# A change to a kernel

A Trainium2 kernel in Tile for eight cores. Each change is traced through the code before it is run; then its result is given, and at the end why.

## The inputs

From the reference program:

~~~python
D_MODEL = 1024
BATCH = 1
SEQ = 512
DEPTH = 2
HEAD_DIM = 64
ROPE_THETA = 10000.0
NORM_EPS = 1e-6
NEG_INF = -1e30
Q_BLOCK = 128
A_HEADS = 8
A_TOPK_MAX = 256
IDX_HEADS = 8
IDX_DIM = HEAD_DIM
B_HEADS = 4
B_VDIM = 2 * HEAD_DIM
SUBLN_EPS = 1e-5
C_HEADS = D_MODEL // HEAD_DIM
C_PATTERNS = ((128, 1), (512, 4), (2048, 16))
D_FF = ((8 * D_MODEL // 3 + 127) // 128) * 128
PLE_DIM = 256
N_EVEN = (DEPTH + 1) // 2
N_ODD = DEPTH // 2
EVEN_SPLITS = (
    A_HEADS * HEAD_DIM,
    HEAD_DIM,
    HEAD_DIM,
    IDX_HEADS * IDX_DIM,
    IDX_DIM,
    IDX_HEADS,
    2 * B_HEADS * HEAD_DIM,
    2 * B_HEADS * HEAD_DIM,
    B_HEADS * B_VDIM,
)
EVEN_IN = sum(EVEN_SPLITS)
EVEN_MIX_WIDTH = A_HEADS * HEAD_DIM + B_HEADS * B_VDIM
kernel_name = "hybrid_dsa_diff_dilated_macaron"
f32 = jnp.float32
_drawn_inputs = setup_float32
def setup_float32(seed: int = 0) -> dict:
    key = jax.random.key(0)
    ks = iter(jax.random.split(key, 32))
    def w(shape, fan_in):
        return jax.random.normal(next(ks), shape, f32) * (fan_in ** -0.5)
    def gain(shape):
        return 1.0 + 0.02 * jax.random.normal(next(ks), shape, f32)
    return {
        "x": jax.random.normal(next(ks), (BATCH, SEQ, D_MODEL), f32),
        "p": jax.random.normal(next(ks), (DEPTH, BATCH, SEQ, PLE_DIM), f32),
        "norm_ffn_a": gain((DEPTH, D_MODEL)),
        "ffn_a_wg": w((DEPTH, D_MODEL, D_FF), D_MODEL),
        "ffn_a_wu": w((DEPTH, D_MODEL, D_FF), D_MODEL),
        "ffn_a_wd": w((DEPTH, D_FF, D_MODEL), D_FF),
        "norm_mix": gain((DEPTH, D_MODEL)),
        "norm_ffn_b": gain((DEPTH, D_MODEL)),
        "ffn_b_wg": w((DEPTH, D_MODEL, D_FF), D_MODEL),
        "ffn_b_wu": w((DEPTH, D_MODEL, D_FF), D_MODEL),
        "ffn_b_wd": w((DEPTH, D_FF, D_MODEL), D_FF),
        "norm_ple": gain((DEPTH, D_MODEL)),
        "ple_gate": w((DEPTH, D_MODEL, D_MODEL), D_MODEL),
        "ple_proj": w((DEPTH, PLE_DIM, D_MODEL), PLE_DIM),
        "even_w_in": w((N_EVEN, D_MODEL, EVEN_IN), D_MODEL),
        "even_w_out": w((N_EVEN, EVEN_MIX_WIDTH, D_MODEL), EVEN_MIX_WIDTH),
        "diff_lambda_q1": 0.1 * jax.random.normal(next(ks), (N_EVEN, HEAD_DIM), f32),
        "diff_lambda_k1": 0.1 * jax.random.normal(next(ks), (N_EVEN, HEAD_DIM), f32),
        "diff_lambda_q2": 0.1 * jax.random.normal(next(ks), (N_EVEN, HEAD_DIM), f32),
        "diff_lambda_k2": 0.1 * jax.random.normal(next(ks), (N_EVEN, HEAD_DIM), f32),
        "diff_subln": gain((N_EVEN, B_VDIM)),
        "odd_w_in": w((N_ODD, D_MODEL, 3 * C_HEADS * HEAD_DIM), D_MODEL),
        "odd_w_out": w((N_ODD, C_HEADS * HEAD_DIM, D_MODEL), C_HEADS * HEAD_DIM),
        "final_norm": gain((D_MODEL,)),
    }
def setup_float32(seed=0):
    import zlib
    import numpy as np
    out = dict(_drawn_inputs(seed))
    spreads = {}
    factors = {'norm_ffn_a': 4.137,
     'norm_mix': 2.679,
     'norm_ffn_b': 6.581,
     'norm_ple': 64.0,
     'diff_subln': 19.969,
     'final_norm': 8.476}
    for name, (base, spread) in spreads.items():
        noise = np.random.default_rng([zlib.crc32(name.encode()), seed]).standard_normal(out[name].shape)
        drawn = base * np.exp(spread * noise) if base else spread * noise
        out[name] = __import__('jax').numpy.asarray(drawn.astype(out[name].dtype))
    for name, factor in factors.items():
        out[name] = (out[name] * factor).astype(out[name].dtype)
    return out
def setup_inputs():
    return {k: jnp.asarray(v).astype(jnp.bfloat16) for k, v in setup_float32(0).items()}
~~~

## The kernel

This version passes the check below. Parts that the changes do not touch are left out, as marked.

~~~python
import contextlib
import numpy as np
import ml_dtypes
from concourse import mybir
import concourse.bass as bass
F32 = mybir.dt.float32
F16 = mybir.dt.float16
BF16 = mybir.dt.bfloat16
ACT = mybir.ActivationFunctionType
ALU = mybir.AluOpType
AX = mybir.AxisListType
CORES = ("core_a", "core_b", "hbm")
T, D, NS, TC, G, C = 512, 1024, 2, 32, 4, 256
SK = 256
FF = 352
MW = [128, 128, 96]
NEG = -1e30
G8 = [list(range(8))]
LAMBDA_INIT = 0.8 - 0.6 * 1.0
LOADS = (
    ("fa0", 11.0, None),
    ("in0.0", 6.9, None),
# ... lines 23 to 37 left out
    def __init__(self, gen, clock, prio):
        self.gen, self.clock, self.prio = gen, clock, prio
        self.weight = self.need = self.cost = self.val = self.ret = None
        self.blocked = self.done = False
        self.waiters = []
def drive(roots, res, loads, fill):
# ... lines 44 to 53 left out
    def start(t):
        return t.clock if t.cost is None else max(t.clock, free.get(t.cost[0], 0.0))
    def rank(t):
        bulk = t.cost is not None and t.cost[2] == 0.0
        return start(t), bulk, bulk and t is not last, t.prio, t.clock
    while tasks:
# ... lines 60 to 69 left out
        if t.need is not None:
            k, n, waited = t.need
            res[k] -= n
            t.clock = max(t.clock, freed[k]) if waited else t.clock
            t.need = None
        elif t.cost is not None:
# ... lines 76 to 97 left out
        elif k == "join":
# ... lines 99 to 101 left out
            else:
                n.waiters.append(t)
                t.blocked = True
        elif k == "get":
# ... lines 106 to 115 left out
        elif k == "used":
            used.setdefault(req[1], []).append(t.clock)
        else:
            t.cost = req
def input_shard_spec():
    return {
        "ffn_a_wg": (None, None, CORES),
        "ffn_a_wu": (None, None, CORES),
        "ffn_a_wd": (None, CORES, None),
        "ffn_b_wg": (None, None, CORES),
        "ffn_b_wu": (None, None, CORES),
        "ffn_b_wd": (None, CORES, None),
    }
def _tables():
    bf = ml_dtypes.bfloat16
    inv = 1.0 / (10000.0 ** (np.arange(0, 64, 2, dtype=np.float32) / np.float32(64)))
    ang = np.arange(T, dtype=np.float32)[:, None] * inv[None, :].astype(np.float32)
    c, s = np.cos(ang), np.sin(ang)
    cc = np.concatenate([c, c], 1).reshape(NS, 8, TC, 64)
    ss = np.concatenate([-s, s], 1).reshape(NS, 8, TC, 64)
    rope = np.zeros((8, 4, TC, NS, 2, 64), np.float32)
    for cg in range(4):
        f = 0.125 if cg % 2 == 0 else 1.0
        rope[:, cg, :, :, 0] = cc.transpose(1, 2, 0, 3) * f
        rope[:, cg, :, :, 1] = ss.transpose(1, 2, 0, 3) * f
    i = np.arange(T)[:, None]
    j = np.arange(T)[None, :]
    causal = j <= i
    cnt = (causal & (i - j <= 128)).astype(np.float64) + (causal & (i % 4 == j % 4)) + (causal & (i % 16 == j % 16))
    m0 = np.where(causal, 0.0, NEG)
    m1 = np.where(cnt > 0, np.log(np.maximum(cnt, 1.0)), NEG)
    mk = np.zeros((8, 128, 5 * SK), bf)
    def put(col, m, s, keys):
        blk = m[s * SK : (s + 1) * SK][:, keys].reshape(SK, -1, 8, 2, TC // 2).transpose(0, 1, 3, 2, 4).reshape(8, TC, -1)
        hi = blk.astype(bf)
        lo = np.where(blk > NEG / 2, blk - hi.astype(np.float64), 0.0).astype(bf)
        mk[:, 0:TC, col : col + blk.shape[2]] = hi
        mk[:, TC : 2 * TC, col : col + blk.shape[2]] = lo
    put(0, m0, 0, slice(0, SK))
    put(SK, m0, 1, slice(SK, 2 * SK))
    put(2 * SK, m1, 0, slice(0, SK))
    put(3 * SK, m1, 1, slice(0, 2 * SK))
    r = np.arange(128)
    ii = (r[:, None] % 32 == r[None, :] % 32).astype(np.float32)
    mkl = ii.copy()
    mkl[64:] = 0.0
    sel = np.zeros((128, 2, 128), np.float32)
    for ch in range(2):
        sel[ch * 32 : ch * 32 + 32, ch] = ii[:32]
    cb = np.concatenate([mkl, sel.reshape(128, 256), np.eye(128)], 1).astype(bf)
    dp = np.zeros((2, 2, 32, 2, 32), np.float32)
    for a in range(2):
        for e in range(2):
            dp[a, e, :, a, :] = np.eye(32)
    c16 = dp.reshape(128, 64).astype(np.float16)
    c32 = np.concatenate([ii, np.eye(128)], 1).astype(np.float32)
    return rope.reshape(8 * 128, NS * 128), mk.reshape(8 * 128, 5 * SK), cb, c16, c32
def kernel(tc, ins, outs):
    nc = tc.nc
    pe, act, dve, pool_e, sp = nc.tensor, nc.scalar, nc.vector, nc.gpsimd, nc.sync
    rope_np, mk_np, cb_np, c16_np, c32_np = _tables()
    d_rope = nc.inline_tensor(rope_np, name="t_rope")
# ... lines 178 to 181 left out
    SYNC_DEP = mybir.DependencyInfo(mybir.DependencyClass.Sync, mybir.DependencyReason.DATA)
    with contextlib.ExitStack() as es:
        cst = es.enter_context(tc.sbuf_pool(name="cst", bufs=1))
        wts = es.enter_context(tc.sbuf_pool(name="wts", bufs=1))
        ap_ = es.enter_context(tc.sbuf_pool(name="actp", bufs=1))
        att = es.enter_context(tc.sbuf_pool(name="att", bufs=1))
        sm = es.enter_context(tc.sbuf_pool(name="sm", bufs=4))
        psp = es.enter_context(tc.psum_pool(name="psp", bufs=7))
        psw = es.enter_context(tc.psum_pool(name="psw", bufs=1))
        drm = es.enter_context(tc.tile_pool(name="drm", bufs=1, space=bass.MemoryType.DRAM))
        def ps(dt=F32, name="ps"):
            return psp.tile([128, 512 if dt == F32 else 1024], dt, name=name, tag="b")
        mark = [cst.tile([1, 1], F32, name=f"mark{s}") for s in range(NS)]
        for s in range(NS):
            m = pool_e.memset(mark[s][:], 0.0)
            tc.hold_ready_signals(G8, m.ins, stream=f"s{s}")
        h = [cst.tile([128, C], F32, name=f"h{s}") for s in range(NS)]
        xin = [cst.tile([128, C], BF16, name=f"xin{s}") for s in range(NS)]
        prow = cst.tile([TC, 2, NS, 256], BF16, name="prow")
        warm = cst.tile([128, 1], F32, name="warm")
        dve.memset(warm[:], 0.0)
        apid = act.partition_id()
        for s in range(NS):
            act.dma_start(out=xin[s][:], in_=ins["x"][0, bass.ds(apid * TC + s * SK, TC), :].rearrange("t (q c) -> q t c", q=G))
        rope = cst.tile([128, NS, 2, 64], F32, name="rope")
        act.activation(warm[:], warm[:], ACT.Exp)
        c32 = cst.tile([128, 512], F32, name="c32")
        sp.dma_start(out=c32[:, 0:256], in_=d_c32[:, :])
        gall = cst.tile([64, 128], BF16, name="gall")
        GN = ("norm_ffn_a", "norm_mix", "norm_ffn_b", "norm_ple")
        def load_gain(i):
            sp.dma_start(out=gall[i * 16 : i * 16 + 16, :], in_=ins[GN[i]][:, :].rearrange("l (k p) -> (l k) p", p=128))
# ... lines 214 to 217 left out
        c16 = cst.tile([128, 320], F16, name="c16")
        II32, ID32, II32m, ON32 = c32[:, 0:128], c32[:, 128:256], c32[:, 256:384], c32[:, 384:512]
# ... lines 220 to 223 left out
        dve.tensor_scalar(HALF16, ID32, 0.5, None, op0=ALU.mult)
        mhalf = cst.tile([128, 1], F32, name="mhalf")
# ... lines 226 to 228 left out
        def wdma(out, in_):
            d = sp.dma_start(out=out, in_=in_)
            n = min(depth[0], cap[0])
            if len(flight) >= n:
                tc.add_manual_dep(d.ins, flight[-n].ins.name, SYNC_DEP, reason="bounded loads in flight")
            flight.append(d)
        def load_ffn(which, layer):
            wg = wts.tile([128, 8, FF], BF16, name="wg", tag="wg", bufs=2)
            wu = wts.tile([128, 8, FF], BF16, name="wu", tag="wu", bufs=2)
            wd = wts.tile([128, 3, D], BF16, name="wd", tag="wd", bufs=2)
            sg = ins[f"ffn_{which}_wg"][layer].rearrange("(k p) f -> p k f", p=128)
            su = ins[f"ffn_{which}_wu"][layer].rearrange("(k p) f -> p k f", p=128)
            for k in range(0, 8, 4):
                wdma(wg[:, k : k + 4, :], sg[:, k : k + 4, :])
                wdma(wu[:, k : k + 4, :], su[:, k : k + 4, :])
                if len(flight) == 2:
                    pid = sp.partition_id()
                    sp.dma_start(out=rope[:].rearrange("p a b c -> p (a b c)"), in_=d_rope[bass.ds(pid * 128, 128), :])
                    rank.append(pid)
            sd = ins[f"ffn_{which}_wd"][layer]
            depth[0] = 2 if len(flight) == 4 else 3
            for k in range(2):
                wdma(wd[:, k, :], sd[k * 128 : k * 128 + 128, :])
            depth[0] = 3
            wdma(wd[0:96, 2, :], sd[256:352, :])
            return wg, wu, wd
        def load_mat(src, k, n, tag="w16", by_row=False):
            sr = src.rearrange("(k p) f -> p k f", p=128)
            cuts = [(c, min(1024, n - c)) for c in range(0, n, 1024)]
            chunks = [wts.tile([128, k, m], BF16, name=tag, tag=tag, bufs=4 if tag == "w16" else 1) for _, m in cuts]
            order = [(x, i) for i in range(k) for x in range(len(cuts))] if by_row else [(x, i) for x in range(len(cuts)) for i in range(k)]
            for x, i in order:
                c, m = cuts[x]
                wdma(chunks[x][:, i, :], sr[:, i, c : c + m])
            return chunks
        W = {}
        W["fa0"] = load_ffn("a", 0)
        pid = rank[0]
        depth[0] = 4
        W["in0"] = load_mat(ins["even_w_in"][0], 8, 2760, by_row=True)
        depth[0] = 3
        wdma(DP16, d_c16[:, :])
        mk = cst.tile([128, 5 * SK], BF16, name="mk")
        wdma(mk[:], d_mk[bass.ds(pid * 128, 128), :])
        cb = cst.tile([128, 512], BF16, name="cb")
        wdma(cb[:], d_cb[:, :])
        MKL, SELb, IDb = cb[:, 0:128], cb[:, 128:384].rearrange("p (c n) -> p c n", c=2), cb[:, 384:512]
        gfin = cst.tile([128, C], BF16, name="gfin")
        lqk = cst.tile([128, 4, 64], BF16, name="lqk")
        for i, n in enumerate(("diff_lambda_q1", "diff_lambda_k1", "diff_lambda_q2", "diff_lambda_k2")):
            wdma(lqk[:, i, :], ins[n][0].partition_broadcast(128))
        subl = cst.tile([128, 1], BF16, name="subl")
        wdma(subl[:], ins["diff_subln"][0].rearrange("(d o) -> d o", o=1))
        W["out0"] = load_mat(ins["even_w_out"][0], 8, 1024)
        W["fb0"] = load_ffn("b", 0)
        for L in range(2):
            for s in range(NS):
                wdma(prow[:, L, s, :], ins["p"][L, 0, bass.ds(pid * TC + s * SK, TC), :])
        W["pp0"] = load_mat(ins["ple_proj"][0], 2, 1024, "pp")
        cap[0] = 2
# ... lines 289 to 300 left out
        g16 = cst.tile([64, 128], F32, name="g16")
        gTa = cst.tile([128, 8, 2, G], F32, name="gTa")
        def gains():
            yield "D", 0.15, 0.1
            dve.tensor_copy(g16[:], gall[:])
            yield GET
            yield "P", 0.15, 0.15
            ptg = ps(name="ptg")
            pe.transpose(ptg[:, 0:64], g16[:], ID32[0:64, 0:64])
            yield "D", 0.25, 0.1
            dve.tensor_copy(gTa[:], ptg[:, 0:64].rearrange("p (i q j) -> p i j q", q=G, j=2))
            dve.tensor_scalar(gTa[:, 6:8], gTa[:, 6:8], 0.5, None, op0=ALU.mult)
            yield PUT
        gT = {(n, l): gTa[:, i * 2 + l] for i, n in enumerate(GN) for l in range(2)}
        selb = []
        for s in range(NS):
            t_ = att.tile([128, (s + 1) * 128], BF16, name=f"selb{s}")
            pool_e.memset(t_[:], 0.0)
            selb.append(t_)
        coef = cst.tile([128, 1], F32, name="coef")
        dpc = cst.tile([128, 64], F16, name="dpc")
        dve.memset(coef[:], 1.0)
        subs = cst.tile([128, 1], F32, name="subs")
        GET = ("get", "psum", 1)
        PUT = ("put", "psum", 1)
        ORDER_DEP = mybir.DependencyInfo(mybir.DependencyClass.NoSync, mybir.DependencyReason.DATA)
        turn = []
        def in_turn(*insts):
            for i in insts:
                if turn:
                    tc.add_manual_dep(i.ins, turn[-1].ins.name, ORDER_DEP, reason="issue order on Pool")
                turn.append(i)
        def open_behind(s, ap):
            m = pool_e.tensor_copy(mark[s][:], ap)
            in_turn(m)
            tc.hold_ready_signals(G8, m.ins, stream=f"s{s}")
        pend = [None] * NS
        def landed(s, po):
            def upd():
                yield "D", 0.35, 0.1
                dve.tensor_copy(h[s][:], po)
            pend[s] = (po, (yield "fork", upd(), -0.5))
        vlast = [None] * NS
        Dn = [ap_.tile([128, 128], F16, name=f"Dn{s}") for s in range(NS)]
        def rstd(s, opens=False, over=None):
            yield "A", 0.4, 0.2
            junk = ap_.tile([128, C], BF16, name="junk", bufs=2)
            ss = sm.tile([128, 1], F32, name=f"ss{s}")
            act.activation(junk[:], h[s][:] if pend[s] is None else pend[s][0], ACT.Square, accum_out=ss[:])
            if pend[s] is not None:
                yield "join", pend[s][1]
# ... lines 352 to 356 left out
            if over is not None:
                yield "D", 0.08, 0.1
                rv = sm.tile([128, 1], F32, name=f"rv{s}", bufs=1)
                dve.reciprocal(rv[:], over[:])
            yield GET
            yield "P", 0.14, 0.15
            pm = ps(name="pm")
            pe.matmul(pm[:, 0:1], lhsT=II32m, rhs=ss[:], start=True, stop=True)
            yield "D", 0.1, 0.1
            v = sm.tile([128, 1], F32, name=f"v{s}")
# ... lines 367 to 373 left out
            r = sm.tile([128, 1], F32, name=f"r{s}")
            in_turn(pool_e.tensor_tensor(out=r[:], in0=v[:], in1=mhalf[:], op=ALU.pow))
            return r
        def norm_T(s, g, opens=True):
            h16 = ap_.tile([128, C], F16, name=f"h16_{s}")
            def half(after):
                if after is not None:
                    yield "join", after[1]
                yield "G", 0.45, 0.1
                in_turn(pool_e.tensor_copy(h16[:], h[s][:]))
# ... lines 384 to 389 left out
        def norm_own(s, g, opens=True):
            yield "A", 0.3, 0.1
            h16 = ap_.tile([128, C], F16, name=f"h16_{s}")
            act.copy(h16[:], pend[s][0])
            rt = yield "fork", rstd(s, opens, vlast[s])
            return (yield from turned(s, h16, g)), rt
        def turned(s, h16, g):
# ... lines 397 to 402 left out
            hT = ap_.tile([128, 2, 128], F16, name=f"hT{s}")
# ... lines 404 to 411 left out
        def kt_own(hT, k):
            q, j = k // 2, k % 2
            return hT[:, j, q * TC : (q + 1) * TC]
        def own_mm(po, hT, w, cols, nk=8):
            width = max(sum(n for _, n, _ in rngs) for rngs in cols)
            for k in range(nk):
                if k % 2 == 0:
                    yield "P", width / 512 * 0.53, 0.0, 32
                own_k(po, hT, w, cols, k, nk)
        def own_k(po, hT, w, cols, k, nk=8):
            if True:
                for cg, rngs in enumerate(cols):
                    for x, (o, n, off) in enumerate(rngs):
                        first = x == 0
                        while n > 0:
                            m = min(n, 1024 - o % 1024)
                            pe.matmul(po[cg * TC : (cg + 1) * TC, off : off + m], lhsT=kt_own(hT, k), rhs=w[o // 1024][:, k, o % 1024 : o % 1024 + m], start=(k == 0 and first), stop=(k == nk - 1), skip_group_check=(m < n or not first or len(rngs) > 1))
                            o, n, off, first = o + m, n - m, off + m, False
        def ffn(s, wname, g):
            wg, wu, wd = W[wname]
            hT = yield from norm_T(s, g, wname != "fa0")
            al = ap_.tile([128, 8, 2, 128], F16, name=f"al{s}", tag=f"ex{s}")
# ... lines 434 to 438 left out
            hf = ap_.tile([128, 3, SK], F16, name=f"hf{s}")
            def post(m, gu):
                yield "A", 0.3, 0.15
                n = MW[m]
                th = ap_.tile([128, 256], F32, name="th", bufs=2)
# ... lines 444 to 448 left out
                sl = ap_.tile([128, 256], F32, name="sl", bufs=2)
# ... lines 450 to 469 left out
            rso = ap_.tile([128, 8, C], F16, name=f"rso{s}")
            def evac(S2, pd, e):
                yield "AD"[e], 0.3, 0.1
                (act.copy, dve.tensor_copy)[e](rso[:, S2, :], pd)
                return None
            def down(pd, i, S, ms):
                for m in ms:
                    for q in range(G):
                        pe.matmul(pd[q * TC : (q + 1) * TC, i * C : (i + 1) * C], lhsT=hf[0 : MW[m], m, S * TC : (S + 1) * TC], rhs=wd[0 : MW[m], m, q * C : (q + 1) * C], start=(m == 0), stop=(m == 2))
            def last(e1, e2):
                yield "join", e1
                yield "join", e2
                yield PUT
# ... lines 483 to 491 left out
            for s2 in range(4):
# ... lines 493 to 498 left out
                for i in range(2):
                    S = s2 * 2 + i
# ... lines 501 to 507 left out
            rsi = ap_.tile([128, 8, C], F16, name=f"rsi{s}", tag=f"ex{s}")
# ... lines 509 to 521 left out
        def rope_tile(xv, n0, n1, nh, outs_, s, r):
            yield "D", 2.1 * nh / 8, 0.1
            a = ap_.tile([128, nh, 64], F32, name=f"ra{nh}", tag=f"ra{nh}")
            b = ap_.tile([128, nh, 64], F32, name=f"rb{nh}")
            P = n1 - n0
            dve.scalar_tensor_tensor(out=a[n0:n1], in0=xv, scalar=r[n0:n1], in1=rope[n0:n1, s, 0, :].unsqueeze(1).broadcast_to([P, nh, 64]), op0=ALU.mult, op1=ALU.mult)
            for x in range(2):
                d0, s0 = x * 32, (1 - x) * 32
                dve.scalar_tensor_tensor(out=b[n0:n1, :, d0 : d0 + 32], in0=xv[:, :, s0 : s0 + 32], scalar=r[n0:n1], in1=rope[n0:n1, s, 1, d0 : d0 + 32].unsqueeze(1).broadcast_to([P, nh, 32]), op0=ALU.mult, op1=ALU.mult)
            for o in outs_:
                dve.tensor_tensor(out=o, in0=a[n0:n1], in1=b[n0:n1], op=ALU.add)
        def rope_k(x, out, s):
            yield "G", 1.2, 0.1
            a = ap_.tile([128, 64], F32, name=f"ka{s}")
            b = ap_.tile([128, 64], F32, name=f"kb{s}")
            in_turn(pool_e.tensor_tensor(out=a[:], in0=x[:], in1=rope[:, s, 0, :], op=ALU.mult))
            for h0 in range(2):
                d0, s0 = h0 * 32, (1 - h0) * 32
                in_turn(pool_e.tensor_tensor(out=b[:, d0 : d0 + 32], in0=x[:, s0 : s0 + 32], in1=rope[:, s, 1, d0 : d0 + 32], op=ALU.mult))
            for d in range(2):
                in_turn(pool_e.tensor_tensor(out=out[:, d, :], in0=a[:], in1=b[:], op=ALU.add))
        def tr4(x16):
            yield GET
            yield "P", 0.3, 0.15
            pt = ps(F16, name="ptq")
            for hp in range(4):
                pe.transpose(pt[:, hp * 128 : hp * 128 + 128], x16[:, hp * 128 : hp * 128 + 128], ID16)
            return pt[:, 0:512].rearrange("p (a c t) -> p a c t", a=4, c=G)
        def scores(s, q_of, i, K, slot_of, mask=None):
            yield "P", (0.38 if mask else 0.16) + 0.13 * s * (2 if mask else 1), 0.15, 32
            S = ps(name="S")
# ... lines 553 to 563 left out
        def head(s, q_of, i, K, slot_of, mask, n, eng, pv):
# ... lines 565 to 568 left out
            S = yield from scores(s, q_of, i, K, slot_of, mask)
            yield "D", 0.33 * (s + 1), 0.1
            nm = sm.tile([128, 1], F32, name=f"nm{s}", bufs=4)
            dve.tensor_reduce(out=nm[:], in_=S[:, 0:nk], axis=AX.X, op=ALU.max, negate=True)
            yield "A", 0.2 + 0.2 * (s + 1), 0.15
            P = ap_.tile([128, nk], F16, name=f"P{s}", bufs=3)
            sum_ = sm.tile([128, 1], F32, name=f"sum{s}", bufs=4)
# ... lines 576 to 578 left out
            ri = sm.tile([128, 1], F32, name=f"ri{s}", bufs=4)
            dve.reciprocal(ri[:], sum_[:])
            yield "A", 0.26, 0.1
            Dm = ap_.tile([128, n], F16, name=f"D{n}", bufs=4)
            act.activation(Dm[:], ID16 if n == 128 else dpc[:], ACT.Copy, scale=ri[:])
            yield GET
            yield "P", 0.08 * nkt, 0.15
            pt = ps(name="ptp")
            for kt in range(nkt):
                pe.matmul(pt[:, kt * n : kt * n + n], lhsT=P[:, kt * 128 : kt * 128 + 128], rhs=Dm[:], start=True, stop=True)
            PT = ap_.tile([128, nkt * n], F16, name=f"PT{n}{s}", bufs=2)
            e = i % 2 if eng is None else eng
            yield "AD"[e], 0.2 + nkt * n / 512 * 0.4, 0.1
            (act.copy, dve.tensor_copy)[e](PT[:], pt[:, 0 : nkt * n])
            yield PUT
            yield "P", 0.08 * nkt, 0.1
            pv(i, PT)
            yield "put", f"h{s}", 1
        def out_proj(s, mT, w):
            yield GET
            yield "P", 0.53, 0.01
            po = ps(name="po")
            pe.matmul(po[:, 0:C], lhsT=ID32, rhs=h[s][:], start=True, stop=False, skip_group_check=True)
            yield "P", 1.05, 0.15, 32
            for k in range(8):
                for q in range(G):
                    pe.matmul(po[q * TC : (q + 1) * TC, 0:C], lhsT=mT[:, k, :], rhs=w[0][:, k, q * C : (q + 1) * C], start=False, stop=(k == 7), skip_group_check=True)
            yield from landed(s, po[:, 0:C])
        Kt = {0: [None, None], 1: [None, None]}
        Vt = {0: [None, None], 1: [None, None]}
        def transfer(busy, lat):
            yield "X", busy, lat
        def kv_gather(s, L, Ks, nslot, Vparts):
            K = att.tile([128, 8, nslot, TC], F16, name=f"K{L}{s}", tag=f"K{s}")
            Vs = [att.tile([128, 2, n], F16, name=f"V{L}{s}{i}", tag=f"V{s}{i}") for i, (_, n, _) in enumerate(Vparts)]
            with tc.collective(replica_groups=G8, shared_outs=[K[:]] + [v[:] for v in Vs], sems=1 + len(Vs), stream=f"s{s}") as cc:
                i0 = cc.remote_dma_broadcast_einops(K[:], Ks[:], remote_sem=cc.sems[0], repeat="R p s c -> S p R s c")
                iv = []
                for i, (src, n, g) in enumerate(Vparts):
                    m = n // g
                    incs = [cc.remote_dma_broadcast_einops(Vs[i][:, :, x * m : x * m + m], src(x), remote_sem=cc.sems[1 + i], repeat="R (k p) c -> S (R p) k c", sizes={"k": 2}) for x in range(g)]
                    iv.append(sum(incs))
                in_turn(*cc.triggers)
                cc.wait_inc(cc.sems[0], i0, acquire=[K[:]])
                for i, x in enumerate(iv):
                    cc.wait_inc(cc.sems[1 + i], x, acquire=[Vs[i][:]])
            Kt[L][s], Vt[L][s] = K, Vs
        def topk(s, Sc):
            yield "A", 0.35, 0.1
            nc_ = (s + 1) * SK // 2
            isc = ap_.tile([64, nc_], F32, name=f"isc{s}")
            act.copy(isc[:, 0:nc_], Sc[0:64, 0:nc_])
            yield PUT
            Lst = ap_.tile([64, 128], F32, name=f"Lst{s}")
            wk = ap_.tile([64, nc_], F32, name=f"wk{s}")
            for r in range(16):
                yield "D", 0.2 + 0.13 * s, 0.15
                cur = isc if r == 0 else wk
                dve.max(out=Lst[:, r * 8 : r * 8 + 8], in_=cur[:, 0:nc_])
                if r < 15:
                    yield "D", 0.2 + 0.13 * s, 0.15
                    dve.match_replace(out=wk[:, 0:nc_], in_to_replace=Lst[:, r * 8 : r * 8 + 8], in_values=cur[:, 0:nc_], imm_value=-3e38)
            yield GET
            yield "P", 0.1, 0.15
            ptl = ps(name="ptl")
            pe.transpose(ptl[:, 0:64], Lst[:], ID32[0:64, 0:64])
            yield "A", 0.25, 0.15
            LT = ap_.tile([128, 2, 2, 32], F32, name=f"LT{s}")
            act.copy(LT[:], ptl[:, 0:64].rearrange("p (c q) -> p c q", c=2).unsqueeze(2).broadcast_to([128, 2, 2, 32]))
            yield PUT
            yield GET
            yield "P", 0.2, 0.15
            pab = ps(name="pab")
            for c in range(2):
                pe.transpose(pab[0:64, c * 128 : c * 128 + 128], LT[:, c].rearrange("p a b -> p (a b)"), ID32)
            yield "A", 0.3, 0.15
            AB = ap_.tile([64, 2, 128], F32, name=f"AB{s}")
            act.copy(AB[:].rearrange("p a b -> p (a b)"), pab[0:64, 0:256])
            yield PUT
            yield "D", 1.2, 0.1
            mn = ap_.tile([64, 129], F32, name=f"mn{s}")
            dve.tensor_tensor(out=mn[:, 0:127], in0=AB[:, 0, 0:127], in1=AB[:, 1, 126::-1], op=ALU.min)
            dve.tensor_copy(mn[:, 127:129], AB[:, :, 127])
            thr = sm.tile([64, 1], F32, name=f"thr{s}", bufs=1)
            dve.tensor_reduce(out=thr[:], in_=mn[:], axis=AX.X, op=ALU.max)
            dve.tensor_scalar(thr[:], thr[:], -1e29, None, op0=ALU.max)
            dve.tensor_scalar(selb[s][0:64, :], isc[:, 0:nc_], thr[:], NEG, op0=ALU.is_lt, op1=ALU.mult)
        def mixer0(s):
            nk = (s + 1) * SK
            nkt = 2 * (s + 1)
            nc_ = nk // 2
            w = W["in0"]
            hT, rt = yield from norm_own(s, gT["norm_mix", 0])
            P1COLS = [[(0, 512, 0)], [(640, 512, 0)], [(1224, 512, 0)], [(1736, 512, 0)]]
            P2COLS = [[(2248, 128, 0), (576, 64, 128)], [(2376, 128, 0), (512, 64, 128)], [(2504, 128, 0), (1152, 64, 128)], [(2632, 128, 0), (1152, 64, 128)]]
            yield "get", "burst", 1
            yield "get", "psum", 3
            p1, p2, p4 = ps(name="p1"), ps(name="p2"), ps(name="p4")
            if s == 0:
                for k in range(8):
# ... lines 679 to 681 left out
                    own_k(p1, hT, w, P1COLS, k)
            else:
                yield "weight", "in0"
                yield from own_mm(p2, hT, w, P2COLS)
            def side():
                r = yield "join", rt
                kk16 = ap_.tile([128, 2, 64], F16, name=f"kk16{s}")
                yield "A", 0.25, 0.1
                xk = ap_.tile([128, 64], F32, name=f"xk{s}")
# ... lines 691 to 693 left out
                V16 = ap_.tile([128, 256], F16, name=f"V16{s}")
                act.activation(V16[:, 0:128], p2[:, 0:128], ACT.Copy, scale=r[:])
                act.activation(V16[0:32, 128:256].rearrange("p (a b) -> p a b", a=2), p2[0:32, 128:192].unsqueeze(1).broadcast_to([32, 2, 64]), ACT.Copy, scale=r[0:32])
                yield PUT
                yield "join", rk
                yield GET
                yield "P", 0.15, 0.15
                ptk = ps(F16, name="ptk")
                pe.transpose(ptk[:, 0:128], kk16[:].rearrange("p a b -> p (a b)"), ID16)
                yield "A", 0.2, 0.1
                Ks = ap_.tile([128, 6, TC], F16, name=f"Ks{s}")
                act.copy(Ks[:, 4:6, :], ptk[:, 0:128].rearrange("p (a b) -> p a b", a=4)[:, 1:4:2, :])
                yield PUT
                return Ks, V16
            sd = yield "fork", side()
            if s > 0:
                yield from own_mm(p1, hT, w, P1COLS)
            yield "P", 0.2, 0.1, 32
            for k in range(8):
                for g_ in range(4):
                    pe.matmul(p4[g_ * TC : (g_ + 1) * TC, 0:2], lhsT=kt_own(hT, k), rhs=w[1][:, k, 192 + g_ : 200 : 4], start=(k == 0), stop=(k == 7))
            yield "used", "in0"
            yield "put", "burst", 1
            x1 = ap_.tile([128, 512], F16, name=f"x16{s}")
# ... lines 718 to 722 left out
            yield "A", 0.3, 0.1
            act.copy(Ks[:, 0:4, :], t1[:, :, 3, :])
            kv_gather(s, 0, Ks, 6, [(lambda x: V16[x * TC : (x + 1) * TC, 0:128], 512, 4), (lambda x: V16[0:TC, 128:256], 128, 1)])
            kx = yield "fork", transfer(2.0, 1.0)
            yield "A", 0.45, 0.1
            qT = att.tile([128, 3, 4, TC], F16, name=f"qT{s}", tag=f"qT{s}")
            act.copy(qT[:], t1[:, :, 0:3, :].rearrange("p a c t -> p c a t"))
            yield PUT
            wi = sm.tile([128, 2], F32, name=f"wi{s}", bufs=1)
            dve.tensor_scalar(wi[:], p4[:, 0:2], r[:], None, op0=ALU.mult)
            yield PUT
            yield "join", kx
            K, V = Kt[0], Vt[0]
            wII = ap_.tile([128, 2, 32], F16, name=f"wII{s}")
            yield "D", 0.25, 0.1
            for i in range(2):
                dve.tensor_scalar(wII[:, i, :], II32[:, 0:32], wi[:, i : i + 1], None, op0=ALU.mult)
            rls = []
            for i in range(2):
                yield GET
                S = yield from scores(s, lambda hp: qT[:, 1, hp, :], i, K, lambda hp: 5)
                yield "A", 0.2 + 0.2 * (s + 1), 0.15
                rl = ap_.tile([128, nk], F16, name=f"rl{s}{i}")
                act.activation(rl[:], S[:, 0:nk], ACT.Relu)
                yield PUT
                rls.append(rl)
            yield GET
            yield "P", 0.35 * (s + 1), 0.15
            sc = ps(name="sc")
            for c in range(2):
                o = sc[c * 32 : c * 32 + 32, 0:nc_]
                masked = s == 0 or c == 1
                for i in range(2):
                    pe.matmul(o, lhsT=wII[:, i, :], rhs=rls[i][:, c * nc_ : (c + 1) * nc_], start=(i == 0), stop=(i == 1 and not masked))
                if masked:
                    mo = c * nc_ if s == 0 else SK
                    pe.matmul(o, lhsT=MKL[:, 0:32], rhs=mk[:, mo : mo + nc_], start=False, stop=True)
            tk = yield "fork", topk(s, sc), -0.5
            mT = att.tile([128, 8, TC], F16, name=f"mT{s}")
            def heads_b():
                yield GET
                OB = ps(name="OB")
                def pv(i, PT):
                    for hp2 in range(2):
                        hp = i * 2 + hp2
                        for kt in range(nkt):
                            pe.matmul(OB[:, hp * TC : (hp + 1) * TC], lhsT=V[kt // 2][0][:, kt % 2, hp * 128 : hp * 128 + 128], rhs=PT[:, kt * 64 + hp2 * TC : kt * 64 + (hp2 + 1) * TC], start=(kt == 0), stop=(kt == nkt - 1))
                def b_mask(s2):
                    return [(MKL, mk[:, s * SK : (s + 1) * SK], 0, SK)] if s2 == s else []
                hs = []
                for i in range(2):
                    hs.append((yield "fork", head(s, lambda hp: qT[:, 2, hp, :], i, K, lambda hp: hp, b_mask, 64, 0, pv)))
                for x in hs:
                    yield "join", x
                yield "A", 0.25, 0.15
                sq = ap_.tile([128, 128], F32, name=f"sq{s}")
                act.activation(sq[:], OB[:, 0:128], ACT.Square)
                yield GET
                yield "P", 0.2, 0.15
                pv_ = ps(name="pv")
                pe.matmul(pv_[:, 0:1], lhsT=sq[:], rhs=ON32[:, 0:1], start=True, stop=True)
                yield "D", 0.1, 0.1
                v2 = sm.tile([128, 1], F32, name=f"v2{s}", bufs=1)
# ... lines 786 to 788 left out
                r2 = sm.tile([128, 1], F32, name=f"r2{s}", bufs=1)
                in_turn(pool_e.tensor_tensor(out=r2[:], in0=v2[:], in1=mhalf[:], op=ALU.pow))
                yield "D", 0.2, 0.1
                dg = ap_.tile([128, 128], F32, name=f"dg{s}")
                dve.tensor_scalar(dg[:], ID32, r2[:], None, op0=ALU.mult)
                yield GET
                yield "P", 0.25, 0.15
                pv2 = ps(name="pv2")
                pe.matmul(pv2[:, 0:128], lhsT=ON32, rhs=dg[:], start=True, stop=True)
                yield "A", 0.25, 0.15
                vv_ = ap_.tile([128, 128], F32, name=f"vv2{s}")
                act.activation(vv_[:], pv2[:, 0:128], ACT.Copy, scale=128.0)
                yield PUT
                yield "D", 0.25, 0.1
                dve.scalar_tensor_tensor(out=mT[:, 4:8, :].rearrange("p a b -> p (a b)"), in0=OB[:, 0:128], scalar=subs[:], in1=vv_[:], op0=ALU.mult, op1=ALU.mult)
                yield PUT
            hb = yield "fork", heads_b()
            yield "join", tk
            yield GET
            OA = ps(name="OA")
            def a_mask(s2):
                if s == 0:
                    return [(SELb[:, 0, :], selb[s][:], 0, 128), (SELb[:, 1, :], selb[s][:], 128, 256)]
                return [(SELb[:, s2, :], selb[s][:], 0, SK)]
            def pva(i, PT):
                for kt in range(nkt):
                    pe.matmul(OA[:, i * 128 : i * 128 + 128], lhsT=V[kt // 2][1][:, kt % 2, :], rhs=PT[:, kt * 128 : kt * 128 + 128], start=(kt == 0), stop=(kt == nkt - 1))
            hs = []
            for i in range(2):
                hs.append((yield "fork", head(s, lambda hp: qT[:, 0, hp, :], i, K, lambda hp: 4, a_mask, 128, None, pva)))
            for x in hs:
                yield "join", x
            yield "A", 0.3, 0.1
            oav = OA[:, 0:256].rearrange("p (a b) -> p a b", a=4)
            for e in range(2):
                (dve.tensor_copy, act.copy)[e](mT[e * 64 : e * 64 + 64, 0:4, :], oav[e * 64 : e * 64 + 64, :, e * TC : (e + 1) * TC])
            yield PUT
            yield "join", hb
# ... lines 827 to 829 left out
        def mixer1(s):
# ... lines 831 to 835 left out
            yield "get", "psum", 2
            p1, p2 = ps(name="p1"), ps(name="p2")
            yield from own_mm(p1, hT, w, [[(0, 512, 0)], [(1024, 512, 0)], [(512, 512, 0)], [(1536, 512, 0)]])
            x1 = ap_.tile([128, 512], F16, name=f"x16{s}")
            V16 = ap_.tile([128, 256], F16, name=f"V16{s}")
            def vside():
                yield from own_mm(p2, hT, w, [[(2048 + g_ * 256, 256, 0)] for g_ in range(G)])
                yield "used", "in1"
                yield "put", "burst", 1
                r = yield "join", rt
                yield "A", 0.35, 0.1
                act.activation(V16[:], p2[:, 0:256], ACT.Copy, scale=r[:])
                yield PUT
# ... lines 849 to 854 left out
            Ks = ap_.tile([128, 8, TC], F16, name=f"Ksb{s}")
            for x in range(2):
                (act.copy, dve.tensor_copy)[x](Ks[:, x * 4 : x * 4 + 4, :], t1[:, :, 1 + 2 * x, :])
            yield "join", vs
            kv_gather(s, 1, Ks, 8, [(lambda x: V16[x * TC : (x + 1) * TC, :], 512, 2), (lambda x: V16[(x + 2) * TC : (x + 3) * TC, :], 512, 2)])
            kx = yield "fork", transfer(2.9, 0.4)
            yield "A", 0.3, 0.1
            qT = att.tile([128, 2, 4, TC], F16, name=f"qTb{s}", tag=f"qT{s}")
# ... lines 863 to 865 left out
            K, V = Kt[1], Vt[1]
            def mask(s2):
                o = 2 * SK if s == 0 else 3 * SK + s2 * SK
                return [(MKL, mk[:, o : o + SK], 0, SK)]
            mT = att.tile([128, 8, TC], F16, name=f"mT{s}")
            yield GET
            O = ps(name="O")
            qsel = lambda hp: qT[:, hp // 4, hp % 4, :]
            def pv(i, PT):
                for hp2 in range(2):
                    hp = i * 2 + hp2
                    for kt in range(nkt):
                        pe.matmul(O[:, hp * 64 : hp * 64 + 64], lhsT=V[kt // 2][hp // 4][:, kt % 2, (hp % 4) * 128 : (hp % 4) * 128 + 128], rhs=PT[:, kt * 128 + hp2 * 64 : kt * 128 + hp2 * 64 + 64], start=(kt == 0), stop=(kt == nkt - 1))
# ... lines 879 to 891 left out
        def ple_pre(s, L):
# ... lines 893 to 898 left out
            t_ = cst.tile([128, 2, TC], BF16, name=f"pT{s}{L}")
# ... lines 900 to 910 left out
        def ple(s, L):
# ... lines 912 to 919 left out
            th = ap_.tile([128, C], F32, name="th", bufs=2)
            act.activation(th[:], pg[:, 0:C], ACT.Tanh, scale=r[:])
            yield "D", 0.8, 0.1
            t2 = ap_.tile([128, C], F32, name="sl", bufs=2)
            dve.scalar_tensor_tensor(out=t2[:], in0=th[:], scalar=1.0, in1=pg[:, C : 2 * C], op0=ALU.add, op1=ALU.mult)
            dve.scalar_tensor_tensor(out=h[s][:], in0=t2[:], scalar=0.5, in1=h[s][:], op0=ALU.mult, op1=ALU.add)
            yield PUT
        def final(s):
            r = yield from rstd(s, True)
            yield "D", 0.4, 0.1
            y = ap_.tile([128, C], BF16, name=f"y{s}")
            dve.scalar_tensor_tensor(out=y[:], in0=h[s][:], scalar=r[:], in1=gfin[:], op0=ALU.mult, op1=ALU.mult)
            ya = att.tile([128, 8, C], BF16, name=f"ya{s}", tag=f"K{s}")
            with tc.collective(replica_groups=G8, shared_outs=[ya[:]], sems=1, stream=f"s{s}") as cc:
                inc = cc.remote_dma_broadcast_einops(ya[:], y[:], remote_sem=cc.sems[0], repeat="R p f -> S p R f")
                in_turn(*cc.triggers)
                cc.wait_inc(cc.sems[0], inc, acquire=[ya[:]])
            ov = outs[0][0, s * SK : (s + 1) * SK, :].rearrange("(r t) (q c) -> q t r c", r=8, q=G)
            for q in range(G):
                (sp, act)[q % 2 if s == NS - 1 else 0].dma_start(out=ov[q], in_=ya[q * TC : (q + 1) * TC])
        def stream(s):
            yield "prio", 0.0 + s * 0.5
            yield from ffn(s, "fa0", gT["norm_ffn_a", 0])
            yield "prio", 2.0 + s * 0.5
            yield from mixer0(s)
            yield "prio", 4.0 + s * 0.5
            yield from ffn(s, "fb0", gT["norm_ffn_b", 0])
            yield "prio", 6.0 + s * 0.5
            yield from ple(s, 0)
            yield "prio", 8.0 + s * 0.5
            yield from ffn(s, "fa1", gT["norm_ffn_a", 1])
            yield "prio", 10.0 + s * 0.5
            yield from mixer1(s)
            yield "prio", 12.0 + s * 0.5
            yield from ffn(s, "fb1", gT["norm_ffn_b", 1])
            yield "prio", 14.0 + s * 0.5
            yield from ple(s, 1)
            yield "prio", 16.0 + s * 0.5
            yield from final(s)
        def setup():
            lp = sm.tile([128, 2, 64], F32, name="lp", bufs=1)
            yield "D", 0.4, 0.1
            dve.tensor_tensor(out=lp[:], in0=lqk[:, 0:4:2, :], in1=lqk[:, 1:4:2, :], op=ALU.mult)
            ls = sm.tile([128, 2], F32, name="ls", bufs=1)
            dve.tensor_reduce(out=ls[:], in_=lp[:], axis=AX.X, op=ALU.add)
            le = sm.tile([128, 2], F32, name="le", bufs=1)
            yield "A", 0.1, 0.1
            act.activation(le[:], ls[:], ACT.Exp)
            yield "D", 0.6, 0.1
            nlam = sm.tile([128, 1], F32, name="nlam", bufs=1)
            dve.tensor_tensor(out=nlam[:], in0=le[:, 1:2], in1=le[:, 0:1], op=ALU.subtract)
            dve.tensor_scalar(nlam[:], nlam[:], -LAMBDA_INIT, None, op0=ALU.add)
            for a in range(2):
                dve.tensor_copy(coef[a * 64 + 32 : a * 64 + 64], nlam[a * 64 + 32 : a * 64 + 64])
            dve.tensor_scalar(dpc[:], DP16, coef[:], None, op0=ALU.mult)
            dve.tensor_scalar(subs[:], subl[:], 1.0 - LAMBDA_INIT, None, op0=ALU.mult)
        dummy = psw.tile([128, 512], F32, name="dummy")
        def fill(gap, at):
            if gap > 0.6:
                for _ in range(int(gap * (0.75 if at > 16.0 else 0.35) / 0.12)):
                    pe.matmul(dummy[:, 0:256], lhsT=ID16, rhs=c16f, start=True, stop=True)
        ET = mybir.EngineType
        with tc.manual_schedule(engines={ET.PE, ET.Activation, ET.DVE}):
            drive([(gains(), 4.6, -1.0), (stream(0), 3.6, 0.0), (stream(1), 4.1, 1.0), (setup(), 38.0, 2.0)], {"psum": 7, "h0": 3, "h1": 3, "burst": 1}, LOADS, fill)
~~~

## The check

Each version is built for the chip and then run in the instruction-level simulator with its race detector on. The run must end, and the outputs must be finite and agree with the reference within bounds. A version can fail by a data race, a semaphore race, a deadlock, NaN or inf, wrong values, a read of memory that it has not written, or a refusal by the build. The simulator fills memory that was never written with NaN and refuses most reads of bytes that still belong to an earlier tile. Tile gives a tile its slot at its first write; tiles of one tag take their slots in the order in which the code first writes them, while other ready work may be reordered; a deadlock over slots is found when the kernel is built.

## Change 1, to the kernel above

~~~diff
--- before.py
+++ after.py
@@ -159,10 +159,10 @@
     ii = (r[:, None] % 32 == r[None, :] % 32).astype(np.float32)
     mkl = ii.copy()
     mkl[64:] = 0.0
-    sel = np.zeros((128, 2, 128), np.float32)
-    for ch in range(2):
+    sel = np.zeros((128, 4, 128), np.float32)
+    for ch in range(4):
         sel[ch * 32 : ch * 32 + 32, ch] = ii[:32]
-    cb = np.concatenate([mkl, sel.reshape(128, 256), np.eye(128)], 1).astype(bf)
+    cb = np.concatenate([mkl, sel.reshape(128, 512), np.eye(128)], 1).astype(bf)
     dp = np.zeros((2, 2, 32, 2, 32), np.float32)
     for a in range(2):
         for e in range(2):
@@ -270,9 +270,9 @@
         wdma(DP16, d_c16[:, :])
         mk = cst.tile([128, 5 * SK], BF16, name="mk")
         wdma(mk[:], d_mk[bass.ds(pid * 128, 128), :])
-        cb = cst.tile([128, 512], BF16, name="cb")
+        cb = cst.tile([128, 768], BF16, name="cb")
         wdma(cb[:], d_cb[:, :])
-        MKL, SELb, IDb = cb[:, 0:128], cb[:, 128:384].rearrange("p (c n) -> p c n", c=2), cb[:, 384:512]
+        MKL, SELb, IDb = cb[:, 0:128], cb[:, 128:640].rearrange("p (c n) -> p c n", c=4), cb[:, 640:768]
         gfin = cst.tile([128, C], BF16, name="gfin")
         lqk = cst.tile([128, 4, 64], BF16, name="lqk")
         for i, n in enumerate(("diff_lambda_q1", "diff_lambda_k1", "diff_lambda_q2", "diff_lambda_k2")):
@@ -314,9 +314,9 @@
         gT = {(n, l): gTa[:, i * 2 + l] for i, n in enumerate(GN) for l in range(2)}
         selb = []
         for s in range(NS):
-            t_ = att.tile([128, (s + 1) * 128], BF16, name=f"selb{s}")
-            pool_e.memset(t_[:], 0.0)
-            selb.append(t_)
+            selb.append(att.tile([128, (s + 1) * 64], BF16, name=f"selb{s}"))
+        half2 = cst.tile([64, 2, 128], F32, name="half2")
+        pool_e.memset(half2[:], 0.0)
         coef = cst.tile([128, 1], F32, name="coef")
         dpc = cst.tile([128, 64], F16, name="dpc")
         dve.memset(coef[:], 1.0)
@@ -624,49 +624,64 @@
                     cc.wait_inc(cc.sems[1 + i], x, acquire=[Vs[i][:]])
             Kt[L][s], Vt[L][s] = K, Vs
         def topk(s, Sc):
-            yield "A", 0.35, 0.1
-            nc_ = (s + 1) * SK // 2
-            isc = ap_.tile([64, nc_], F32, name=f"isc{s}")
-            act.copy(isc[:, 0:nc_], Sc[0:64, 0:nc_])
-            yield PUT
-            Lst = ap_.tile([64, 128], F32, name=f"Lst{s}")
-            wk = ap_.tile([64, nc_], F32, name=f"wk{s}")
-            for r in range(16):
-                yield "D", 0.2 + 0.13 * s, 0.15
+            yield "A", 0.3, 0.1
+            L = (s + 1) * SK // 4
+            isc = ap_.tile([128, L], F32, name=f"isc{s}")
+            act.copy(isc[:], Sc[:, 0:L])
+            yield PUT
+            Lst = ap_.tile([128, L], F32, name=f"Lst{s}")
+            wk = ap_.tile([128, L], F32, name=f"wk{s}")
+            for r in range(L // 8):
+                yield "D", 0.13 + 0.07 * s, 0.15
                 cur = isc if r == 0 else wk
-                dve.max(out=Lst[:, r * 8 : r * 8 + 8], in_=cur[:, 0:nc_])
-                if r < 15:
-                    yield "D", 0.2 + 0.13 * s, 0.15
-                    dve.match_replace(out=wk[:, 0:nc_], in_to_replace=Lst[:, r * 8 : r * 8 + 8], in_values=cur[:, 0:nc_], imm_value=-3e38)
-            yield GET
-            yield "P", 0.1, 0.15
-            ptl = ps(name="ptl")
-            pe.transpose(ptl[:, 0:64], Lst[:], ID32[0:64, 0:64])
+                dve.max(out=Lst[:, r * 8 : r * 8 + 8], in_=cur[:])
+                if r < L // 8 - 1:
+                    yield "D", 0.13 + 0.07 * s, 0.15
+                    dve.match_replace(out=wk[:], in_to_replace=Lst[:, r * 8 : r * 8 + 8], in_values=cur[:], imm_value=-3e38)
+            yield GET
+            yield "P", 0.26 + 0.2 * s, 0.15
+            pq = ps(name="pq")
+            for e in range(2):
+                pe.matmul(pq[0:64, e * L : e * L + L], lhsT=ID32[:, e * 64 : e * 64 + 64], rhs=Lst[:], start=True, stop=True)
             yield "A", 0.25, 0.15
-            LT = ap_.tile([128, 2, 2, 32], F32, name=f"LT{s}")
-            act.copy(LT[:], ptl[:, 0:64].rearrange("p (c q) -> p c q", c=2).unsqueeze(2).broadcast_to([128, 2, 2, 32]))
-            yield PUT
-            yield GET
-            yield "P", 0.2, 0.15
+            B2 = ap_.tile([64, L], F32, name=f"B2{s}")
+            act.copy(B2[:], pq[0:64, L : 2 * L])
+            bm = [ap_.tile([64, 128], F32, name=f"bm{s}{x}") for x in range(2)]
+            yield "D", 0.26, 0.15
+            Br = B2[:, L - 1 :: -1]
+            dve.tensor_tensor(out=bm[0][:, 0:L], in0=pq[0:64, 0:L], in1=Br, op=ALU.max)
+            if L == 64:
+                dve.tensor_tensor(out=bm[0][:, 64:128], in0=pq[0:64, 0:L], in1=Br, op=ALU.min)
+            yield PUT
+            x = 0
+            for d in (64, 32, 16, 8, 4, 2, 1)[L == 64 :]:
+                yield "D", 0.26, 0.15
+                src, dst = [t_[:].rearrange("p (n e d) -> p n e d", e=2, d=d) for t_ in (bm[x], bm[1 - x])]
+                dve.tensor_tensor(out=dst[:, :, 0, :], in0=src[:, :, 0, :], in1=src[:, :, 1, :], op=ALU.max)
+                dve.tensor_tensor(out=dst[:, :, 1, :], in0=src[:, :, 0, :], in1=src[:, :, 1, :], op=ALU.min)
+                x = 1 - x
+            M = bm[x]
+            yield GET
+            yield "P", 0.3, 0.15
             pab = ps(name="pab")
             for c in range(2):
-                pe.transpose(pab[0:64, c * 128 : c * 128 + 128], LT[:, c].rearrange("p a b -> p (a b)"), ID32)
+                pe.matmul(pab[:, c * 128 : c * 128 + 128], lhsT=half2[:, c, :], rhs=M[:], start=True, stop=True)
             yield "A", 0.3, 0.15
-            AB = ap_.tile([64, 2, 128], F32, name=f"AB{s}")
-            act.copy(AB[:].rearrange("p a b -> p (a b)"), pab[0:64, 0:256])
-            yield PUT
-            yield "D", 1.2, 0.1
-            mn = ap_.tile([64, 129], F32, name=f"mn{s}")
+            AB = ap_.tile([128, 2, 128], F32, name=f"AB{s}")
+            act.copy(AB[:].rearrange("p a b -> p (a b)"), pab[:, 0:256])
+            yield PUT
+            yield "D", 0.8, 0.1
+            mn = ap_.tile([128, 129], F32, name=f"mn{s}")
             dve.tensor_tensor(out=mn[:, 0:127], in0=AB[:, 0, 0:127], in1=AB[:, 1, 126::-1], op=ALU.min)
             dve.tensor_copy(mn[:, 127:129], AB[:, :, 127])
-            thr = sm.tile([64, 1], F32, name=f"thr{s}", bufs=1)
+            thr = sm.tile([128, 1], F32, name=f"thr{s}", bufs=1)
             dve.tensor_reduce(out=thr[:], in_=mn[:], axis=AX.X, op=ALU.max)
             dve.tensor_scalar(thr[:], thr[:], -1e29, None, op0=ALU.max)
-            dve.tensor_scalar(selb[s][0:64, :], isc[:, 0:nc_], thr[:], NEG, op0=ALU.is_lt, op1=ALU.mult)
+            dve.tensor_scalar(selb[s][:], isc[:], thr[:], NEG, op0=ALU.is_lt, op1=ALU.mult)
         def mixer0(s):
             nk = (s + 1) * SK
             nkt = 2 * (s + 1)
-            nc_ = nk // 2
+            nc_ = nk // 4
             w = W["in0"]
             hT, rt = yield from norm_own(s, gT["norm_mix", 0])
             P1COLS = [[(0, 512, 0)], [(640, 512, 0)], [(1224, 512, 0)], [(1736, 512, 0)]]
@@ -749,13 +764,13 @@
             yield GET
             yield "P", 0.35 * (s + 1), 0.15
             sc = ps(name="sc")
-            for c in range(2):
+            for c in range(4):
                 o = sc[c * 32 : c * 32 + 32, 0:nc_]
-                masked = s == 0 or c == 1
+                masked = s == 0 or c > 1
                 for i in range(2):
                     pe.matmul(o, lhsT=wII[:, i, :], rhs=rls[i][:, c * nc_ : (c + 1) * nc_], start=(i == 0), stop=(i == 1 and not masked))
                 if masked:
-                    mo = c * nc_ if s == 0 else SK
+                    mo = c * nc_ if s == 0 else SK + (c - 2) * nc_
                     pe.matmul(o, lhsT=MKL[:, 0:32], rhs=mk[:, mo : mo + nc_], start=False, stop=True)
             tk = yield "fork", topk(s, sc), -0.5
             mT = att.tile([128, 8, TC], F16, name=f"mT{s}")
@@ -807,9 +822,8 @@
             yield GET
             OA = ps(name="OA")
             def a_mask(s2):
-                if s == 0:
-                    return [(SELb[:, 0, :], selb[s][:], 0, 128), (SELb[:, 1, :], selb[s][:], 128, 256)]
-                return [(SELb[:, s2, :], selb[s][:], 0, SK)]
+                n = SK // nc_
+                return [(SELb[:, s2 * n * s + x, :], selb[s][:], x * nc_, (x + 1) * nc_) for x in range(n)]
             def pva(i, PT):
                 for kt in range(nkt):
                     pe.matmul(OA[:, i * 128 : i * 128 + 128], lhsT=V[kt // 2][1][:, kt % 2, :], rhs=PT[:, kt * 128 : kt * 128 + 128], start=(kt == 0), stop=(kt == nkt - 1))
@@ -957,6 +971,9 @@
             yield "prio", 16.0 + s * 0.5
             yield from final(s)
         def setup():
+            yield "G", 0.5, 0.1
+            for c in range(2):
+                in_turn(pool_e.tensor_copy(half2[c * 32 : c * 32 + 32, c, :], II32[c * 32 : c * 32 + 32, :]))
             lp = sm.tile([128, 2, 64], F32, name="lp", bufs=1)
             yield "D", 0.4, 0.1
             dve.tensor_tensor(out=lp[:], in0=lqk[:, 0:4:2, :], in1=lqk[:, 1:4:2, :], op=ALU.mult)
~~~

### Trace

1. Hunks in order.
 - `_tables`: `sel` goes from two to four groups, so `cb` is 128+512+128 = 768 columns.
 - Load of `cb`: the tile is 768 wide; `SELb` is columns 128:640 with c=4, `IDb` is 640:768.
 - `selb`: width (s+1)*64, memset removed. New `half2` [64,2,128] F32, zeroed on Pool.
 - `topk`: four lists on 128 partitions, full sort, a merge network over `bm`, PSUM tiles `pq` and `pab`, and `thr` on 128 partitions.
 - `mixer0`: `nc_ = nk // 4`; `sc` is written in four quadrants.
 - `a_mask`: indices for four groups.
 - `setup`: two Pool copies fill `half2` first.

2. Constants. `sel[ch*32 : ch*32+32, ch] = ii[:32]` for ch 0..3 covers rows 0..127; row ch*32+q selects output m when m%32 == q. The reshape is [128,512], and the views 0:128, 128:640 and 640:768 match it. The `inline_tensor` line for `d_cb` is left out; the DMA copies `d_cb[:, :]` into a tile of the table's own shape.

3. Score quadrants. For s=0, nk=256 and nc_=64: c=0 reads `rls[i][:, 0:64]`, c=3 reads 192:256, with mask columns `mo` = 0, 64, 128, 192. For s=1, nc_=128: c=0,1 are unmasked, c=2 has mo=256, c=3 has mo=384, inside the 256:512 block that `put(SK, m0, 1, ...)` fills. Keys 0..255 are all causal for those queries, so the unmasked pair is right. Could four `start=True` groups in one bank clear one another? Each output is `c*32 : c*32+32`, its own quadrant; the Trainium skill's PSUM page bounds the zero region by bank and quadrant. Each group also finishes before the next opens.

4. Sorting. `isc` is [128,L], L=64 or 128, and `Sc[:, 0:L]` is written on all four quadrants. s=0 makes 8 rounds of 8: the first fills `Lst[:, 0:8]` from `isc`, a middle one 32:40 from `wk`, the last 56:64. s=1 makes 16 rounds, the last filling 120:128. `match_replace` is skipped only in the last round, so every column of `Lst` is written and `wk` is written at r=0 before r=1 reads it. Ties at -1e30 or 0 take one replacement per listed maximum, and even a -3e38 that surfaced would stay finite.

5. `pq`. `ID32[:, e*64 : e*64+64]` is [128,64], `rhs=Lst` is [128,L], and the output is partitions 0..63, columns e*L to e*L+L, at most 256 of 512 F32 columns. e=0 gives groups 0 and 1; e=1 brings groups 2 and 3 down to partitions 0..63. Does the second start spoil the first half? It clears bits, not data, and nothing accumulates there. An identity product of finite values adds only zeros. If its rounding differed from a transpose, `thr` could miss an element by an ulp; this would affect a boundary key, not whole rows.

6. First merge step. `B2` copies the second half, and `Br = B2[:, L-1::-1]` runs L-1 down to 0. The DVE operands are one PSUM and one SBUF tensor, both starting at partition 0, which the one-PSUM-input rule allows. ACT reads the bank before DVE does, because DVE needs `B2`. For L=128, the maximum of A[j] and B[127-j] is the top 128, bitonic, and fills `bm[0]`. For L=64, the maximum fills 0:64 and the minimum fills 64:128, so all 128 columns are written.

7. Network. `[L == 64 :]` slices from 1 for s=0: d = 32..1, six steps. For s=1 it runs 64..1, seven steps. At d=32 the view is n=2, e=2, so the two 64-halves are sorted separately, with the larger set in front. At d=64, n=1; at d=1, n=64. Source and destination are different tiles, and each step writes e=0 and e=1, hence all 128 columns. x ends at 0 after six steps and 1 after seven; `M = bm[x]` is the last destination. M is descending: group 0 with 2, and group 1 with 3.

8. Threshold. `half2[k, c, m]` is `II32[k, m]` for k in c's 32 rows, else zero, so `pab[:, c*128 : ...]` repeats list c on all 128 partitions by m%32. K is 64 on both operands and the output is 128 by 128. `mn` takes min(A[i], B[126-i]) plus A[127] and B[127]; its maximum is the 128th largest of the union. That is the same rank as the removed code, and top 128 per pair is enough for it. `isc` row c*32+q meets `thr` of the same q.

9. `selb` without its memset: does any row stay unwritten? `tensor_scalar(selb[s][:], isc[:], thr[:], ...)` writes 128 rows and all L columns before `heads` for A run, since `yield "join", tk` stands before them. Rows 64..127 now carry groups 2 and 3 and need no zeros.

10. `a_mask`. s=0: n=4, SELb indices 0..3, ranges 0:64 through 192:256. s=1: n=2; s2=0 uses 0,1 and s2=1 uses 2,3, ranges 0:128 and 128:256. The width of `selb[s]` equals each range. The consumer in `scores` is left out; the removed form already supplied two entries for s=0.

11. Who writes `half2` before PE reads it? Pool memset is traced early; the copies stand at the head of `setup`, a root at 38.0. If `pab` were traced before them, PE would read zeros and `thr` would be wrong. `setup` also writes `dpc`, which the B heads read in `act.activation(Dm[:], ... dpc[:] ...)`. The B heads fork just after `topk` and reach Dm after a score, a maximum and an exponential; `topk` reaches `pab` after 15 DVE steps (s=0) plus a merge. So `half2`, written ahead of `dpc`, has more slack than `dpc`. `setup` does grow by about 0.6 before `dpc`; the deciding lines of `drive` are partly left out, and the printed ones show no overrun.

12. Pool order. The copies join `turn`; they wait only for the memset and `c32`, both early and independent of any collective, so no cycle appears. Memset and copies use SBUF only, on the same partitions and so the same Q7 core. Tile tracks Pool-to-PE through `half2`.

13. PSUM budget: PUT for `sc`, GET/PUT for `pq`, GET/PUT for `pab`. The removed form had the same three pairs, and each PUT follows the last traced reader. Space: `cb` +512, `half2` +1024, `selb` -384; in `ap_`, `isc` and `wk` -768 each, `Lst` -256, `LT` -1024, `B2` +768, `bm` +2048, netting 0. Growth is 1152 bytes.

14. Forecast. No step found a fault. The riskiest new access is PE's read of `half2`, closed as far as printed by the copies standing first in `setup`, ahead of `dpc`, which is needed sooner. What remains is the unseen `drive` timing for `dpc` and the unseen `scores` mask loop. The version should pass.

Verdict before the run: it passes the check (chance of passing: 83 in 100).

### Result

The version passed the check.

## Why change 1 passed

A near version failed with a data race:

~~~text
concourse.bass_interp.WorkerRaceCondition: Worker process crashed during simulation: 2 (exit code 1), 3 (exit code 1), 5 (exit code 1), 6 (exit code 1), 7 (exit code 1)
[cut]
~~~

From that version to this one:

~~~diff
--- before.py
+++ after.py
@@ -316,4 +316,6 @@
         for s in range(NS):
             selb.append(att.tile([128, (s + 1) * 64], BF16, name=f"selb{s}"))
+        half2 = cst.tile([64, 2, 128], F32, name="half2")
+        pool_e.memset(half2[:], 0.0)
         coef = cst.tile([128, 1], F32, name="coef")
         dpc = cst.tile([128, 64], F16, name="dpc")
@@ -638,9 +640,8 @@
                     dve.match_replace(out=wk[:], in_to_replace=Lst[:, r * 8 : r * 8 + 8], in_values=cur[:], imm_value=-3e38)
             yield GET
-            yield "P", 0.15 + 0.15 * s, 0.15, 32
+            yield "P", 0.26 + 0.2 * s, 0.15
             pq = ps(name="pq")
-            for c in range(4):
-                g, e = c // 2, c % 2
-                pe.matmul(pq[g * 32 : g * 32 + 32, e * L : e * L + L], lhsT=II32[c * 32 : c * 32 + 32, 0:32], rhs=Lst[c * 32 : c * 32 + 32, :], start=True, stop=True, skip_group_check=True)
+            for e in range(2):
+                pe.matmul(pq[0:64, e * L : e * L + L], lhsT=ID32[:, e * 64 : e * 64 + 64], rhs=Lst[:], start=True, stop=True)
             yield "A", 0.25, 0.15
             B2 = ap_.tile([64, L], F32, name=f"B2{s}")
@@ -665,5 +666,5 @@
             pab = ps(name="pab")
             for c in range(2):
-                pe.matmul(pab[:, c * 128 : c * 128 + 128], lhsT=II32[c * 32 : c * 32 + 32, :], rhs=M[c * 32 : c * 32 + 32, :], start=True, stop=True)
+                pe.matmul(pab[:, c * 128 : c * 128 + 128], lhsT=half2[:, c, :], rhs=M[:], start=True, stop=True)
             yield "A", 0.3, 0.15
             AB = ap_.tile([128, 2, 128], F32, name=f"AB{s}")
@@ -971,4 +972,7 @@
             yield from final(s)
         def setup():
+            yield "G", 0.5, 0.1
+            for c in range(2):
+                in_turn(pool_e.tensor_copy(half2[c * 32 : c * 32 + 32, c, :], II32[c * 32 : c * 32 + 32, :]))
             lp = sm.tile([128, 2, 64], F32, name="lp", bufs=1)
             yield "D", 0.4, 0.1
~~~

The easiest place to break was the pair of matmuls into `pq` and the pair into `pab`. Each pair writes one PSUM bank.

In the near version `lhsT=II32[c * 32 : c * 32 + 32, 0:32]` put c=0 and c=1 on row tiles 0 and 32. Both wrote quadrant 0 of `pq`. c=2 and c=3, from rows 64 and 96, shared quadrant 1. `pab` had the same shape: c=0 and c=1 came from rows 0 and 32, each writing all 128 partitions.

The deciding rule is in the Trainium skill's PSUM page: different row tiles may not access one bank at the same time, and software must order them. Tile gives two TensorE writes queue order only, which does not cover row tiles. That fits `WorkerRaceCondition`; the printed part of the message names no pair, and both tiles were changed together, so which of the two it caught stays open.

Here `lhsT=ID32[:, e * 64 : e * 64 + 64]` with `rhs=Lst[:]` contracts all 128 rows both times. `lhsT=half2[:, c, :]` with `rhs=M[:]` starts at partition 0 with K=64 both times. Within each pair no two different row tiles remain, and the zeros in `half2` do the selecting. Disjoint columns alone had not been enough.

On a chip. No chip run of this version is shown, and a pass in the simulator leaves that open.

The trace in hindsight. The forecast was right, but no step asked about row tiles. Steps 5 and 8 gave the operands that close the risk (128 rows; "K is 64 on both operands") without using them, and step 14 ranked the `half2` read first.

Step 12 is false twice. "they wait only for the memset and `c32`": `in_turn` also orders the copies behind `turn[-1]`. "the same partitions and so the same Q7 core": the c=1 copy starts at partition 32, so cores 0 and 1 serve 32 to 63, where the memset from 0 used cores 2 and 3.

Step 11 rested on the partly unseen `drive`, and step 10 on `scores`. The pass settles both for the simulator, and step 5's rounding doubt within the check's bounds.

To carry over. When a change splits a contraction into partition slices, list for each matmul the start partition of its operands and the bank and quadrants it writes; slices from different row tiles of one tiling mode into one bank and quadrant need ordering beyond the queue, even at disjoint columns.
